# A change to a kernel

A Trainium2 kernel in raw Bass. Each change is traced through the code before it is run; then its result is given, and at the end why.

## The inputs

From the reference program:

~~~python
D_MODEL = 2048
BATCH = 1
SEQ = 256
DEPTH = 1
MIX_WIDTH = D_MODEL
POOL_WIDTH = MIX_WIDTH // 2
POOL_WINDOWS = (2, 4, 8, 16)
POOL_GROUP = POOL_WIDTH // len(POOL_WINDOWS)
ATTN_WIDTH = MIX_WIDTH - POOL_WIDTH
HEAD_DIM = 128
N_HEADS = ATTN_WIDTH // HEAD_DIM
DILATED_PATTERNS = ((128, 1), (512, 4), (2048, 16))
MAX_WINDOW = max(w for w, _ in DILATED_PATTERNS)
Q_BLOCK = 128
IN_WIDTH = POOL_WIDTH + 3 * ATTN_WIDTH
D_FF = 4 * D_MODEL
NORM_EPS = 1e-6
N_MEM = 256
D_MIX = D_MODEL
D_DELTA = D_MIX // 2
D_CONV = D_MIX - D_DELTA
DN_HEADS = 8
DN_HEAD_DIM = D_DELTA // DN_HEADS
DN_CONV_W = 4
DN_CHUNK = 64
CF_CONV_W = 31
XA_HEADS = 4
XA_HEAD_DIM = D_MODEL // XA_HEADS
D_FF_2 = 4 * D_MODEL
EPS = 1e-6
D_IN = 4 * D_DELTA + 2 * DN_HEADS + 2 * D_CONV
_drawn_inputs = setup_inputs
def setup_inputs(seed=0):
    out = dict(first_inputs(seed))
    for name, value in second_inputs(seed + 1).items():
        if name != "x":
            out[name + "_2"] = value
    return out
def setup_inputs(seed=0):
    import zlib
    import numpy as np
    out = dict(_drawn_inputs(seed))
    spreads = {}
    factors = {'norm_mix_g_2': 3.596,
     'dn_norm_g_2': 8.0,
     'cf_dw_b_2': 3.221,
     'cf_ln_g_2': 20.3,
     'cf_ln_b_2': 23.556,
     'norm_xa_g_2': 8.0,
     'norm_mem_g_2': 8.0,
     'norm_mlp_g_2': 12.62,
     'norm_final_g_2': 22.649}
    for name, (base, spread) in spreads.items():
        noise = np.random.default_rng([zlib.crc32(name.encode()), seed]).standard_normal(out[name].shape)
        drawn = base * np.exp(spread * noise) if base else spread * noise
        out[name] = __import__('jax').numpy.asarray(drawn.astype(out[name].dtype))
    for name, factor in factors.items():
        out[name] = (out[name] * factor).astype(out[name].dtype)
    return out
~~~

## The kernel

This version passes the check below. Parts that the changes do not touch are left out, as marked.

~~~python
from contextlib import ExitStack
import numpy as np
import concourse.bass as bass
from concourse import mybir
F32 = mybir.dt.float32
F32R = mybir.dt.float32r
ACT = mybir.ActivationFunctionType
ALU = mybir.AluOpType
AX_X = mybir.AxisListType.X
P = 128
T = 256
TT = T // P
D = 2048
KT = D // P
# ... lines 15 to 18 left out
COLS = 1024
BANK = 512
STEP = 2
NRAW = 5
NSPLIT = 3
AHEAD = 1
UPS = 4
UPT = BANK // P
# ... lines 27 to 40 left out
def shape_constants():
# ... lines 42 to 52 left out
    squares = np.stack([np.asarray(m, np.float32) for m in mats], 1)
# ... lines 54 to 64 left out
    return squares, alibi, np.ascontiguousarray(pool_t, np.float32)
class Own:
    def __init__(self, eng, sem):
        self.eng, self.sem, self.n = eng, sem, 0
    def mark(self, ins):
        self.n += 1
        ins.then_inc(self.sem, 1)
    def wait(self):
        self.eng.wait_ge(self.sem, self.n)
def build(nc, x, mem, vectors, squares, alibi, pool_avg, w_in, pool_w, pool_scale, w_out, w_up, w_down,
          final_g, w_in2, a_log, dt_bias, w_out2, wq, wk, wv, wo, w1, w2, final_g2, out):
    ctx = ExitStack()
    with ctx:
        def sem(name):
            return ctx.enter_context(nc.semaphore(name))
# ... lines 80 to 84 left out
        X = at("residual", [P, TT, D], 0)
        HX = at("stationary", [P, KT, 2, T], 16, F32R)
        HHI, HLO = HX[:, :, 0, :], HX[:, :, 1, :]
        RAW = at("weights_raw", [P, NRAW, STEP, COLS], 48)
        WLO = at("weights_lo", [P, NRAW, STEP, COLS], 48, F32R)
        WHI = at("weights_hi", [P, NSPLIT, STEP, COLS], 88, F32R)
        SQ = at("squares", [P, 11, P], 112)
        VEC = at("vectors", [P, 4, P], 117.5)
        VEC_RAW = at("vectors_raw", [P, 4, P], 121.5 + 84)
# ... lines 94 to 100 left out
        IDENT, TRI, SAME, NEGMASK, ONES = (SQ[:, n, :] for n in range(5))
# ... lines 102 to 177 left out
        BARAW = at("w_ba", [P, KT, NBA], slot(10) + 2)
        BAHI = at("w_ba_hi", [P, KT, NBA], slot(10) + 3, F32R)
        BALO = at("w_ba_lo", [P, KT, NBA], slot(10) + 4, F32R)
# ... lines 181 to 197 left out
        l2r = small("l2r", [P, 2, U16])
        osum = small("osum", [P, U16])
        orst = small("orst", [P, U16])
        KV = at("kv", [P, 4, TT, COLS], slot(1))
        V_0, K_0, K_1, V_1 = (KV[:, n] for n in range(4))
        KXT = at("kx_t", [P, KT, T], slot(8))
        QX = at("qx", [P, TT, D], slot(5))
        QXT = at("qx_t", [P, KT, T], slot(2))
        PX = at("probs", [P, 2, TT, T], slot(7))
        PXT = at("xprobs_t", [P, 2, TT, T], slot(7) + 4)
# ... lines 208 to 214 stand in the diff
        ba_landed = sem("ba_landed")
        gates_landed = sem("gates_landed")
        final_landed = sem("final_landed")
        mem_landed = sem("mem_landed")
        raw_landed = [sem(f"raw_landed{n}") for n in range(NRAW)]
        out_landed = sem("out_landed")
        hi_ready = sem("hi_ready")
        lo_ready = sem("lo_ready")
        w_used = sem("w_used")
        t0_done = sem("t0_done")
        out0 = sem("out0")
        out1 = sem("out1")
        vec_turned = sem("vec_turned")
        zeros_ready = sem("zeros_ready")
        first_landed = sem("first_landed")
        first_hi = sem("first_hi")
        first_lo = sem("first_lo")
# ... lines 232 to 238 left out
        vec_ready = sem("vec_ready")
# ... lines 240 to 243 left out
        ht_hi = sem("ht_hi")
        ht_lo = sem("ht_lo")
# ... lines 246 to 358 left out
        PS = D // (STEP * P)
# ... lines 360 to 362 left out
        HALF_STEPS = 4 * PS + 2 * (HK // STEP)
        UP_PASSES = HALF // BANK
        HALF_PASSES = UP_PASSES + 2
# ... lines 366 to 378 left out
        (H_IN, H_OUT, H_MLP, H_IN2, H_MEM, H_OUT2, H_XQ, H_XO, H_MLP2) = range(9)
        (N_IN, N_ATT, N_POOL, N_MLP, N_F1, N_IN2, N_MEM, N_XQ, N_MLP2, N_F2) = range(NORMS)
        G_IN, G_OUT, G_MLP, G_IN2, G_XQ, G_MEM, G_MLP2, G_F1 = 0, 16, 32, 48, 64, 80, 96, 112
        G_DN = P + CONV * QK_TILES + 3 * HEADS
        def gain(k):
            return VEC[:, k // P, k % P:k % P + 1]
        def rstd_of(n, t):
            return rstd[:, TT * n + t:TT * n + t + 1]
        def tap(j, c):
            return VEC[:, 1, j * QK_TILES + c:j * QK_TILES + c + 1]
        def dw_vec(n, c):
            k = CONV * QK_TILES + n * HEADS + c
            return VEC[:, 1, k:k + 1]
        def dw_tap(j, c):
            k = j * HEADS + c
            return VEC[:, 2 + k // 124, k % 124:k % 124 + 1]
        def blocks(w, j=STEP):
            return w.rearrange("(s j p) n -> s p j n", j=j, p=P)
# ... lines 397 to 404 stand in the diff
                sp.dma_start(RAW[:, s % NRAW], src).then_inc(raw_landed[s % NRAW], 16)
            def load_pass(s0, w, c0, first=0):
# ... lines 407 to 413 stand in the diff
                    sp.wait_ge(w_used, s - NRAW + 1)
                dst = RAW[:, s % NRAW].rearrange("p j (h c) -> p (j h) c", c=BANK)
                sp.dma_start(dst, src).then_inc(raw_landed[s % NRAW], 16)
            def load_mlp(s0, up, down):
                rows = down.rearrange("(h s j p) n -> h s p j n", h=2, j=STEP, p=P)
                for half in range(2):
                    h0 = s0 + half * HALF_STEPS
                    for p in range(UP_PASSES):
                        c0 = half * HALF + p * BANK
                        for k in range(UPS):
                            load_up(h0 + p * UPS + k, blocks(up, KT // UPS)[k, :, :, c0:c0 + BANK])
                    for d in range(2):
                        for k in range(HK // STEP):
                            load(h0 + 4 * PS + d * (HK // STEP) + k, rows[half, k, :, :, d * COLS:(d + 1) * COLS])
            first = blocks(w_in)[0, :, :, IN_COLS[0] * COLS:(IN_COLS[0] + 1) * COLS]
            sp.dma_start(RAW[:, 0, 0], first[:, 0]).then_inc(first_landed, 16)
            sp.dma_start(RAW[:, 0, 1], first[:, 1]).then_inc(raw_landed[0], 16)
            load_x(1)
            for n in range(4):
                for k in range(PS):
                    if (n, k) != (0, 0):
                        load(S_IN + n * PS + k, blocks(w_in)[k, :, :, IN_COLS[n] * COLS:(IN_COLS[n] + 1) * COLS])
# ... lines 436 to 441 stand in the diff
                load_pass(S_OUT + n * PS, w_out, n * COLS, PS // 2)
            load_mlp(S_MLP, w_up, w_down)
            for n in range(6):
                load_pass(S_IN2 + n * PS, w_in2, IN2_COLS[n])
            for n in range(4):
                load_pass(S_KV + n * PS, wk if n < 2 else wv, (n % 2) * COLS)
            for n in range(2):
                load_pass(S_OUT2 + n * PS, w_out2, n * COLS)
            for n in range(2):
                load_pass(S_Q + n * PS, wq, n * COLS)
# ... lines 452 to 454 left out
            for t in range(TT):
                sp.wait_ge(early_final, t + 1)
                sp.dma_start(out[t * P:(t + 1) * P, 0:COLS], X[:, t, 0:COLS]).then_inc(out_landed, 16)
            sp.wait_ge(out_landed, 16 * 2 * TT)
        @block.gpsimd
        def _(pool):
            own = Own(pool, pool_own)
            pool.memset(halves[:], -0.5).then_inc(halves_ready, 1)
            pool.wait_ge(hi_ready, NRAW)
# ... lines 464 to 469 left out
            def root(n, width, power=None, times=None):
                cols = slice(TT * n, TT * n + TT)
                power = halves[:, 0:TT] if power is None else power
                pool.wait_ge(sq_done, TT * (n + 1))
                own.mark(pool.tensor_scalar(ms[:, cols], ss[:, cols], 1.0 / width, EPS, ALU.mult, ALU.add))
                own.wait()
                pool.wait_ge(halves_ready, 2)
                last = pool.tensor_tensor(rstd[:, cols], ms[:, cols], power, ALU.pow)
                if times is not None:
                    own.mark(last)
                    own.wait()
                    last = pool.tensor_tensor(rstd[:, cols], rstd[:, cols], rstd[:, TT * times:TT * times + TT], ALU.mult)
# ... lines 482 to 493 left out
            pool.dma_start(out.rearrange("(t p) d -> p t d", p=P), X[:]).then_inc(parked, 16)
# ... lines 495 to 499 left out
            own.mark(pool.tensor_scalar(l2[:], l2[:], EPS, None, ALU.add))
            own.wait()
            for n in range(2):
                own.mark(pool.tensor_tensor(l2r[:, n, :], l2[:, n, :], halves[:, 0:U16], ALU.pow))
# ... lines 504 to 507 left out
            pool.wait_ge(turned, KT // 2 * (H_MEM + 1))
# ... lines 509 to 515 left out
            own.mark(pool.tensor_scalar(osum[:], osum[:], 1.0 / HD, EPS, ALU.mult, ALU.add))
# ... lines 517 to 519 left out
            pool.dma_start(X[:], out.rearrange("(t p) d -> p t d", p=P)).then_inc(x_back, 16)
# ... lines 521 to 525 left out
            for t in range(TT):
                pool.wait_ge(last_sq, t + 1)
                own.mark(pool.tensor_scalar(ss_part[:, t:t + 1], ss[:, TT * N_F2 + t:TT * N_F2 + t + 1], D * EPS, None, ALU.add))
            for t in range(TT):
                col = slice(TT * N_F2 + t, TT * N_F2 + t + 1)
                part = ss_part[:, t:t + 1]
                own.wait()
                pool.wait_ge(last_sq, TT + 2 * t + 1)
                own.mark(pool.tensor_tensor(part, part, ss_last[:, t, 0:1], ALU.add))
                own.wait()
                pool.wait_ge(last_sq, TT + 2 * t + 2)
                own.mark(pool.tensor_scalar(ms[:, col], ss_last[:, t, 1:2], part, 1.0 / D, ALU.add, ALU.mult))
                own.wait()
# ... lines 539 to 549 stand in the diff
            def turn_tiles(src, first, end, group):
                for k in range(first, end):
                    for t in range(TT):
                        b = 4 * group + (k % (KT // 2)) // 2
                        last = pe.transpose(ps[:, b, (k % 2) * T + t * P:(k % 2) * T + (t + 1) * P], src(k, t), IDENT)
                    if k % 2:
                        last.then_inc(turned, 1)
            def stationary(h, k=KT):
# ... lines 558 to 567 stand in the diff
                before = [n for n in range(p) if GROUPS[n] == group]
                for t, o_free in enumerate((out0, out1)):
                    if t and between:
                        between()
                    if first and before:
                        pe.wait_ge(o_free, before[-1] + 1)
# ... lines 574 to 583 stand in the diff
                            o = ps[:, 4 * group + 2 * t + c, :]
                            pe.matmul(o, xh, WHI[:, slot, j, c * BANK:(c + 1) * BANK], start=first and j == 0, stop=False)
                            pe.matmul(o, xh, WLO[:, low, j, c * BANK:(c + 1) * BANK], start=False, stop=False)
                        for c in range(2):
                            o = ps[:, 4 * group + 2 * t + c, :]
                            mm = pe.matmul(o, xl, WHI[:, slot, j, c * BANK:(c + 1) * BANK], start=False, stop=last and j == STEP - 1)
                    if last and t == 0:
# ... lines 591 to 596 stand in the diff
                    for j in range(STEP):
                        xh = hi[:, k + j, t * P:(t + 1) * P]
                        xl = lo[:, k + j, t * P:(t + 1) * P]
                        pe.matmul(o, xh, WHI[:, slot, j, c * BANK:(c + 1) * BANK], start=False, stop=False)
                        pe.matmul(o, xh, WLO[:, low, j, c * BANK:(c + 1) * BANK], start=False, stop=False)
                        mm = pe.matmul(o, xl, WHI[:, slot, j, c * BANK:(c + 1) * BANK], start=False, stop=j == STEP - 1)
                    mm.then_inc(last_done, 1)
            def gemm_pass(s0, p, during=None, h=None, turn_second=None):
                for k in range(PS):
                    if turn_second and k == 2:
                        pe.wait_ge(ht_lo, KT * h + KT // 2)
# ... lines 608 to 614 stand in the diff
            def first_pass(s0, p, h, src, during=None):
                turn8(src, 0, 1 - GROUPS[p])
                gemm_pass(s0, p, during, h, src)
            def up_step(s, k, p, arriving=None):
                pe.wait_ge(hi_ready, s + 1)
                slot, low, group = s % NSPLIT, s % NRAW, GROUPS[p]
                before = [n for n in range(p) if GROUPS[n] == group]
                nq = KT // UPS
                def both(c, q):
                    col = (q % 2) * BANK + c * P
                    return pe.matmul(ps[:, 4 * group + c, :], WHI[:, slot, q // 2, col:col + P], HX[:, nq * k + q, :, :].rearrange("p a t -> p (a t)"), start=(k, q) == (0, 0), stop=False)
                def low_part(c, q):
                    col = (q % 2) * BANK + c * P
                    return pe.matmul(ps[:, 4 * group + c, 0:T], WLO[:, low, q // 2, col:col + P], HX[:, nq * k + q, 0, :], start=False, stop=(k, q) == (UPS - 1, nq - 1))
                if k < UPS - 1:
                    for q in range(nq):
                        if arriving is not None:
# ... lines 632 to 636 left out
                        if q == 0:
                            pe.wait_ge(lo_ready, s + 1)
                        for c in range(UPT):
                            mm = low_part(c, q)
                else:
                    for n in range(2):
                        for q in range(nq):
                            if arriving is not None and n == 0:
# ... lines 645 to 647 left out
                        if n == 0:
                            pe.wait_ge(lo_ready, s + 1)
                        for q in range(nq):
                            for c in (2 * n, 2 * n + 1):
                                mm = low_part(c, q)
                        if n == 0:
                            mm.then_inc(t0_done, 1)
                mm.then_inc(w_used, 1)
            def mlp(m, s_m, p_m, h, while_last=None):
                pe.wait_ge(ht_lo, KT * h + KT // 2)
                for half in range(2):
                    s0, p0, a0 = s_m + half * HALF_STEPS, p_m + half * HALF_PASSES, 2 * UP_PASSES * m + UP_PASSES * half
                    for p in range(UP_PASSES):
                        for k in range(UPS):
                            if (half, p, k) == (0, 0, 1):
                                left(p0 - 1)
                                turn8(residual, 1, 1)
                            up_step(s0 + p * UPS + k, k, p0 + p, h if (half, p) == (0, 0) else None)
                    for d in range(2):
                        n = HK // STEP
                        if d == 0:
                            pe.wait_ge(at_hi, a0 + UP_PASSES - 1)
                            pe.wait_ge(at_lo, a0 + UP_PASSES - 1)
                        for k in range(n):
                            if d == 0 and k == n - 2:
                                pe.wait_ge(at_hi, a0 + UP_PASSES)
                                pe.wait_ge(at_lo, a0 + UP_PASSES)
                            if while_last and half and d and k == 4:
                                while_last()
                            step(s0 + UP_PASSES * UPS + d * n + k, AHI, ALO, STEP * k, p0 + UP_PASSES + d, k == 0, k == n - 1)
            def keep_busy(n):
                for _ in range(n):
# ... lines 680 to 691 stand in the diff
                    turn8(residual, 1, 1)
            def residual(k, t):
                return X[:, t, k * P:(k + 1) * P]
            def left(p):
# ... lines 696 to 704 stand in the diff
                    for t in range(TT):
                        last = pe.transpose(ps[:, 4 * group + c // 2, (c % 2) * T + t * P:(c % 2) * T + (t + 1) * P], src(c, t), IDENT)
                last.then_inc(done, 1)
            def during_wk_in(k, j):
                if (k, j) == (2, 0):
                    left(P_IN)
                    turn_rows(lambda h, t: Q_ROWS[:, t, h * HD:(h + 1) * HD], 0, qk_turned)
            def during_wv_in(k, j):
                if (k, j) == (2, 0):
                    left(P_IN + 1)
# ... lines 715 to 720 left out
            def turn_probs(h):
# ... lines 722 to 725 left out
                pe.transpose(ps[:, 2 + s, 0:P], S1[:, s, 0:P], IDENT)
                pe.transpose(ps[:, 2 + s, P:T], S1[:, s, P:T], IDENT)
                pe.transpose(ps[:, 2 + s, T:NS], S1[:, s, T:NS], IDENT).then_inc(probs_turned, 1)
# ... lines 729 to 778 left out
            def during_out_b(k, j):
                if (k, j) == (6, 0):
                    left(P_OUT)
                    turn8(residual, 0, 0)
            pe.wait_ge(ht_lo, KT * H_OUT + KT // 2)
            gemm_pass(S_OUT, P_OUT, during_out_a, H_OUT)
            gemm_pass(S_OUT + PS, P_OUT + 1, during_out_b)
            def turn_for_in2():
                left(P_IN2 - 2)
                turn8(residual, 0, 0)
            mlp(0, S_MLP, P_MLP, H_MLP, turn_for_in2)
            def turn_back(src, group, done):
                for t in range(TT):
                    for c in range(HEADS):
                        last = pe.transpose(ps[:, 4 * group + 2 * t + c // 4, (c % 4) * P:(c % 4 + 1) * P], src[:, c, t * P:(t + 1) * P], IDENT)
# ... lines 794 to 798 left out
            def during_q(k, j):
                if (k, j) == (2, 0):
                    left(P_IN2 - 1)
                    turn8(residual, 1, 1)
                elif (k, j) == (PS - 2, 0):
                    stationary(H_IN2)
                    pe.wait_ge(ba_split, 2)
                    for f in range(KT):
                        o = ps[0:NBA, 4, 0:T]
                        pe.matmul(o, BAHI[:, f, :], HHI[:, f, :], start=f == 0, stop=False)
                        pe.matmul(o, BALO[:, f, :], HHI[:, f, :], start=False, stop=False)
                        last = pe.matmul(o, BAHI[:, f, :], HLO[:, f, :], start=False, stop=f == KT - 1)
                    last.then_inc(ba_done, 1)
                elif (k, j) == (PS - 1, 0):
                    pe.wait_ge(ba_columns, 1)
                    for t in range(TT):
                        last = pe.transpose(ps[:, 5, t * NBA:(t + 1) * NBA], BAT[0:NBA, t * P:(t + 1) * P], IDENT[0:NBA, 0:NBA])
# ... lines 816 to 887 left out
            def during_gb(k, j):
                if (k, j) == (0, 1):
                    pe.wait_ge(gram_ready, 2)
                    pe.wait_ge(level0_ready, 1)
                    for u in range(U16):
                        last = pe.transpose(ps[:, 4 + u // 4, (u % 4) * P:(u % 4 + 1) * P], WL[:, u, :], IDENT)
# ... lines 894 to 905 left out
            def during_wk0(k, j):
                if j:
                    return
                if k == 3:
                    pe.wait_ge(ht_lo, KT * (H_MEM + 1))
# ... lines 911 to 927 left out
            def during_wk1(k, j):
# ... lines 929 to 932 left out
                rows = slice(r, r + CHUNK)
                if k % 2 == 0:
# ... lines 935 to 939 left out
                    other = slice(CHUNK - r, P - r)
                    for h in range(HEADS):
                        tokens = slice(t * P + r, t * P + r + CHUNK)
# ... lines 943 to 979 left out
            def during_out1(k, j):
# ... lines 981 to 986 left out
                elif (k, j) == (6, 0):
                    pe.wait_ge(kx_ready, 2)
                    turn8(residual, 0, 1)
            def during_wq0(k, j):
                if (k, j) == (2, 0):
                    left(P_OUT2 + 1)
                    turn8(residual, 1, 0)
            pe.wait_ge(ht_lo, KT * H_IN2 + KT // 2)
# ... lines 995 to 1012 left out
            pe.wait_ge(ht_lo, KT * H_OUT2 + KT // 2)
            gemm_pass(S_OUT2, P_OUT2, during_out0, H_OUT2)
            gemm_pass(S_OUT2 + PS, P_OUT2 + 1, during_out1)
            pe.wait_ge(ht_lo, KT * H_XQ + KT // 2)
# ... lines 1017 to 1023 left out
            def xturn(h, b0):
                pe.wait_ge(xprobs, h + 1)
                for k in range(TT):
                    for q in range(TT):
                        last = pe.transpose(ps[:, b0 + 2 + h % 2, k * T + q * P:k * T + (q + 1) * P], PX[:, h % 2, q, k * P:(k + 1) * P], IDENT)
# ... lines 1029 to 1072 left out
            def during_wo1(k, j):
                if (k, j) == (6, 0):
                    left(P_O)
                    turn8(residual, 0, 1)
            gemm_pass(S_Q + PS, P_Q + 1, during_wq1)
            pe.wait_ge(ht_lo, KT * H_XO + KT // 2)
# ... lines 1079 to 1082 left out
        def _(act):
            own = Own(act, act_own)
            def split_next(s):
# ... lines 1086 to 1091 left out
                act.activation(WHI[:, s % NSPLIT], RAW[:, s % NRAW], ACT.Copy).then_inc(hi_ready, 1)
# ... lines 1093 to 1095 left out
            def split_turned(h, g, half, group):
                split_tiles(h, g, KT // 2 * half, KT // 2 * (half + 1), group)
            def split_tiles(h, g, first, end, group):
                for k in range(first, end):
                    missing = HEADS // 2 if h > H_OUT2 else 0
                    act.wait_ge(turned, KT // 2 * h + k // 2 + 1 - missing)
                    v = ps[:, 4 * group + (k % 8) // 2, (k % 2) * T:(k % 2 + 1) * T]
                    if g is None:
                        act.activation(HHI[:, k, :], v, ACT.Copy).then_inc(ht_hi, 1)
                    else:
                        act.activation(HHI[:, k, :], v, ACT.Copy, scale=gain(g(k))).then_inc(ht_hi, 1)
            def left(s_end, p, t, dst, func=ACT.Copy, norm=None):
# ... lines 1108 to 1113 left out
                if norm is not None:
# ... lines 1115 to 1117 left out
            def ahead(s0):
                for k in range(AHEAD):
                    split_next(s0 + k)
            def mlp(m, s_m, p_m, norm, h, g_of):
                for half in range(2):
                    s0, p0 = s_m + half * HALF_STEPS, p_m + half * HALF_PASSES
                    a0 = 2 * UP_PASSES * m + UP_PASSES * half
                    def second_part(p):
                        g = 4 * GROUPS[p0 + p]
                        for n in range(2):
                            if n == 0:
                                act.wait_ge(t0_done, p0 + p + 1)
                            else:
                                act.wait_ge(w_used, s0 + (p + 1) * UPS)
# ... lines 1132 to 1137 left out
                    for k in range(AHEAD, HALF_STEPS + AHEAD):
                        split_next(s0 + k)
# ... lines 1140 to 1145 left out
                        elif half == 0 and k == 3:
                            act.wait_ge(out1, p_m)
                            squares_of(X, norm, MLP_JUNK)
                        elif m == 0 and half == 1 and k == HALF_STEPS - HK // STEP + 4:
                            split_turned(H_IN2, lambda k: G_IN2 + k, 0, 0)
                        elif m == 1 and half == 1 and k == HALF_STEPS - HK // STEP + 4:
                            for t, o in enumerate((out0, out1)):
                                act.wait_ge(o, p0 + UP_PASSES + 1)
                                act.activation(LAST[:, t, :], X[:, t, 0:COLS], ACT.Square,
                                               accum_out=ss[:, TT * N_F2 + t:TT * N_F2 + t + 1]).then_inc(last_sq, 1)
            def probs(h):
                s = h % 2
                act.wait_ge(max_ready, h + 1)
                act.activation(S1[:, s, 0:P], S1[:, s, 0:P], ACT.Exp, bias=nmax[:, s, 0:1], accum_out=den[:, h, 0:1])
                act.activation(S1[:, s, P:NS], S1[:, s, P:NS], ACT.Exp, bias=nmax[:, s, 1:2], accum_out=den[:, h, 1:2]).then_inc(probs_ready, 1)
            def turned_probs(h):
                s = h % 2
                act.wait_ge(probs_turned, h + 1)
# ... lines 1164 to 1174 stand in the diff
            act.activation(WHI[:, 0, 1], RAW[:, 0, 1], ACT.Copy).then_inc(hi_ready, 1)
            for n in range(4):
# ... lines 1177 to 1183 stand in the diff
                        for n_x in range(3):
                            act.wait_ge(x_landed[n_x], 32 if n_x == 2 else 16)
                        squares_of(X, N_IN)
                    elif n > 0 and k == 0:
                        left(S_IN + n * PS, P_IN + n - 1, 0, PROJ[:, IN_COLS[n - 1], 0, :], norm=N_IN)
                    elif n in (1, 2) and k == 3:
                        act.wait_ge(qk_turned, n)
                        dst, g = ((QT, 0), (KTT, 4))[n - 1]
                        act.activation(dst[:].rearrange("p h t -> p (h t)"), ps[:, g:g + 4, :].rearrange("p b n -> p (b n)"), ACT.Copy).then_inc((qt_ready, kt_ready)[n - 1], 1)
                    if n == 3 and 2 <= k < 2 + HEADS // 2:
# ... lines 1194 to 1247 left out
            for k in range(AHEAD, PS):
                split_next(S_IN2 + k)
                if k == 1:
                    act.wait_ge(out1, P_IN2)
                    squares_of(X, N_F1, ROWS)
                elif k == 2:
                    split_turned(H_IN2, lambda k: G_IN2 + k, 1, 1)
                elif k == 4:
                    act.wait_ge(x_final, TT)
                    squares_of(X, N_IN2)
# ... lines 1258 to 1357 left out
            for k in range(PS):
# ... lines 1359 to 1361 left out
                if k % 2 == 0:
                    n = k // 2
                    t, rows = n // 2, slice(CHUNK * (n % 2), CHUNK * (n % 2) + CHUNK)
                    other = slice(CHUNK - rows.start, P - rows.start)
# ... lines 1366 to 1393 left out
            for k in range(PS):
# ... lines 1395 to 1401 left out
                elif k == 3:
                    for c in range(HEADS):
# ... lines 1404 to 1407 left out
                        act.activation(HHI[:, HEADS + c, :], CS[:, c, :], ACT.Copy).then_inc(ht_hi, 1)
# ... lines 1409 to 1431 left out
            for n in range(2):
                for k in range(PS):
                    split_next(S_Q + n * PS + k)
                    if (n, k) == (0, 1):
                        act.wait_ge(out1, P_OUT2 + 2)
                        squares_of(X, N_XQ, QX)
# ... lines 1438 to 1471 left out
            def square_last(t, c):
                act.wait_ge(last_added, 2 * t + c + 1)
                act.activation(ps[:, 2 * t + c, :], X[:, t, COLS + c * BANK:COLS + (c + 1) * BANK], ACT.Square,
                               accum_out=ss_last[:, t, c:c + 1]).then_inc(last_sq, 1)
            def scale_early(t):
                act.wait_ge(last_rstd, t + 1)
                act.wait_ge(gained, TT)
                act.activation(X[:, t, 0:COLS], X[:, t, 0:COLS], ACT.Copy, scale=rstd_of(N_F2, t)).then_inc(early_final, 1)
# ... lines 1480 to 1489 left out
        def _(dve):
            own = Own(dve, dve_own)
            def split_next(s):
# ... lines 1493 to 1495 left out
                dve.wait_ge(hi_ready, s + 1)
                dve.tensor_tensor(WLO[:, s % NRAW], RAW[:, s % NRAW], WHI[:, s % NSPLIT].bitcast(F32), ALU.subtract).then_inc(lo_ready, 1)
            def split_turned(h, g, half, group):
                split_tiles(h, g, KT // 2 * half, KT // 2 * (half + 1), group)
            def split_tiles(h, g, first, end, group):
                for k in range(first, end):
                    dve.wait_ge(ht_hi, KT * h + k // 2 * 2 + 2)
                    v = ps[:, 4 * group + (k % 8) // 2, (k % 2) * T:(k % 2 + 1) * T]
                    if g is None:
                        dve.tensor_tensor(HLO[:, k, :], v, HHI[:, k, :].bitcast(F32), ALU.subtract).then_inc(ht_lo, 1)
                    else:
                        dve.scalar_tensor_tensor(HLO[:, k, :], v, gain(g(k)), HHI[:, k, :].bitcast(F32), ALU.mult, ALU.subtract).then_inc(ht_lo, 1)
            def left(s_end, p, dst, norm=None):
                dve.wait_ge(w_used, s_end)
                src = ps[:, 4 * GROUPS[p] + 2:4 * GROUPS[p] + 4, :].rearrange("p b n -> p (b n)")
                if norm is None:
# ... lines 1512 to 1515 left out
            def add_residual(s_end, p, c0):
                for t, o in enumerate((out0, out1)):
# ... lines 1518 to 1522 left out
                    v = X[:, t, c0:c0 + COLS]
                    dve.tensor_tensor(v, ps[:, g:g + 2, :].rearrange("p b n -> p (b n)"), v, ALU.add).then_inc(o, 1)
            def ahead(s0):
                for k in range(AHEAD):
                    split_next(s0 + k)
            def add_scaled(s_end, p, c0, norm):
                dve.wait_ge(rstd_ready, norm + 1)
                for t, o in enumerate((out0, out1)):
# ... lines 1531 to 1535 left out
                    v = X[:, t, c0:c0 + COLS]
# ... lines 1537 to 1540 left out
            def mlp(m, s_m, p_m, norm, h, g_of):
                for half in range(2):
                    s0, p0 = s_m + half * HALF_STEPS, p_m + half * HALF_PASSES
# ... lines 1544 to 1554 left out
                    for k in range(AHEAD, HALF_STEPS + AHEAD):
                        split_next(s0 + k)
# ... lines 1557 to 1561 left out
                            split_turned(h, lambda k: g_of + k, 1, 1)
                        elif k == HALF_STEPS // 2 + HK // STEP:
                            add_scaled(s0 + k, p0 + UP_PASSES, 0, norm)
                        elif m == 0 and half == 1 and k == HALF_STEPS - HK // STEP + 4:
                            split_turned(H_IN2, lambda k: G_IN2 + k, 0, 0)
                        elif m == 1 and half == 1 and k == HALF_STEPS - HK // STEP + 6:
                            dve.wait_ge(final_landed, 32)
                            dve.wait_ge(last_sq, TT)
                            for t in range(TT):
                                dve.tensor_tensor(X[:, t, 0:COLS], X[:, t, 0:COLS], GB[:, 0:COLS], ALU.mult).then_inc(gained, 1)
                        elif k == HALF_STEPS and (m, half) != (1, 1):
# ... lines 1573 to 1579 stand in the diff
            def biased(h):
                s = h % 2
                slope = 2.0 ** (-8.0 * (h + 1) / HEADS)
                own.wait()
                own.mark(dve.scalar_tensor_tensor(BIAS[:], ALIBI[:, 0, :], -slope, ALIBI[:, 1, :], ALU.mult, ALU.add))
                own.wait()
                dve.wait_ge(scored, h + 1)
                if h >= 2:
                    dve.wait_ge(probs_turned, h - 1)
                own.mark(dve.scalar_tensor_tensor(S1[:, s, :], ps[:, s, 0:NS], float(HD) ** -0.5, BIAS[:], ALU.mult, ALU.add))
                own.wait()
                own.mark(dve.tensor_reduce(nmax[:, s, 0:1], S1[:, s, 0:P], AX_X, ALU.max))
                own.mark(dve.tensor_reduce(nmax[:, s, 1:2], S1[:, s, P:NS], AX_X, ALU.max))
                own.wait()
                dve.tensor_scalar(nmax[:, s, :], nmax[:, s, :], -1.0, None, ALU.mult).then_inc(max_ready, 1)
            def weighted(h):
                s = h % 2
                dve.wait_ge(attended, h + 1)
                own.mark(dve.reciprocal(rden[:, s, :], den[:, h, :]))
                own.wait()
                for t in range(TT):
                    last = dve.tensor_scalar(Q_ROWS[:, t, h * HD:(h + 1) * HD], ps[:, 2 + s, t * P:(t + 1) * P], rden[:, s, t:t + 1], None, ALU.mult)
                last.then_inc(y_attn, 1)
            def normalised(n, rows):
                dve.wait_ge(rstd_ready, n + 1)
# ... lines 1605 to 1611 stand in the diff
            dve.tensor_tensor(WLO[:, 0, 1], RAW[:, 0, 1], WHI[:, 0, 1].bitcast(F32), ALU.subtract).then_inc(lo_ready, 1)
            for n in range(4):
# ... lines 1614 to 1622 stand in the diff
                        dve.wait_ge(tables_landed, 48)
                        for h in range(2 * k - 2, 2 * k):
                            biased(h)
                    if n == 3 and 2 <= k < 2 + HEADS // 2:
                        for h in range(2 * k - 4, 2 * k - 2):
                            weighted(h)
                    if (n, k) == (3, 6):
                        normalised(N_ATT, Q_ROWS)
                    elif (n, k) == (3, 7):
                        split_turned(H_OUT, lambda k: G_OUT + k, 0, 0)
# ... lines 1633 to 1653 left out
            def final(n, dst):
                dve.wait_ge(final_landed, 16)
                for t in range(TT):
                    dve.wait_ge(rstd_ready, n + 1)
                    dve.scalar_tensor_tensor(dst[:, t, :], X[:, t, :], rstd_of(n, t), GB[:], ALU.mult, ALU.mult).then_inc(x_final, 1)
# ... lines 1659 to 1662 left out
            def conv4_tap(n, j):
# ... lines 1664 to 1667 left out
                for c in range(HEADS):
# ... lines 1669 to 1675 left out
                    if j < CONV - 1:
                        own.mark(last)
# ... lines 1678 to 1704 left out
            def softplus_gate():
                dve.wait_ge(spe_ready, 1)
                own.mark(dve.tensor_scalar(sp_z[:], sp_e[:], 2.0, None, ALU.add))
                own.wait()
                own.mark(dve.reciprocal(sp_z[:], sp_z[:]))
                own.wait()
                own.mark(dve.tensor_tensor(sp_z[:], sp_z[:], sp_e[:], ALU.mult))
                own.wait()
                own.mark(dve.tensor_tensor(sp_q[:], sp_z[:], sp_z[:], ALU.mult))
                own.wait()
                own.mark(dve.tensor_scalar(sp_p[:], sp_q[:], 1.0 / (2 * LOG_TERMS - 1), None, ALU.mult))
                for n in range(LOG_TERMS - 2, 0, -1):
                    own.wait()
                    own.mark(dve.scalar_tensor_tensor(sp_p[:], sp_p[:], 1.0 / (2 * n + 1), sp_q[:], ALU.add, ALU.mult))
                own.wait()
                own.mark(dve.scalar_tensor_tensor(sp_p[:], sp_p[:], 1.0, sp_z[:], ALU.add, ALU.mult))
                own.mark(dve.tensor_scalar(adt[:], adt[:], 0.0, None, ALU.max))
                own.wait()
                own.mark(dve.scalar_tensor_tensor(sp_p[:], sp_p[:], 2.0, adt[:], ALU.mult, ALU.add))
# ... lines 1724 to 1728 left out
            eye = IDENT.unsqueeze(1).broadcast_to([P, U16, P])
            high_units = ps[:, 4:8, :].rearrange("p b (u c) -> p (b u) c", c=P)
            def mask(lv):
                return SQ[:, 5 + lv, :].unsqueeze(1).broadcast_to([P, U16, P])
            for k in range(AHEAD, PS):
# ... lines 1734 to 1736 left out
                elif k == 3:
                    dve.wait_ge(turned, KT // 2 * (H_IN2 + 1))
                    final(N_F1, X)
# ... lines 1740 to 1748 left out
            for k in range(PS):
                split_next(S_IN2 + PS + k)
                if k == 0:
# ... lines 1752 to 1754 left out
                    own.mark(dve.tensor_tensor(adt[:], ba[:, :, HEADS:NBA], dtb[:].unsqueeze(1).broadcast_to([P, TT, HEADS]), ALU.add))
# ... lines 1756 to 1792 left out
            for k in range(PS):
# ... lines 1794 to 1803 left out
                elif k == 3:
                    for u in range(U16):
                        last = dve.tensor_scalar(DIAG[:, u, :], IDENT, gcs[:, u // HEADS, u % HEADS:u % HEADS + 1], None, ALU.mult)
# ... lines 1807 to 1811 left out
                elif k == 5:
                    dve.wait_ge(rows_ready, 1)
                    dve.wait_ge(sq_landed, 16)
                    own.mark(dve.tensor_tensor(DEC[:], high_units, gcs[:].rearrange("p t h -> p (t h)").unsqueeze(2).broadcast_to([P, U16, P]), ALU.subtract))
# ... lines 1816 to 1860 left out
            for k in range(PS):
# ... lines 1862 to 1866 left out
                rows = slice(r, r + CHUNK)
# ... lines 1868 to 1871 left out
                else:
# ... lines 1873 to 1876 left out
                    if r:
                        dve.wait_ge(qs_ready, n + 1)
                        own.mark(dve.tensor_tensor(O[:, t], O[:, t], eg[:, t, :].unsqueeze(2).broadcast_to([P, HEADS, HD]), ALU.mult))
# ... lines 1880 to 1895 left out
            for k in range(PS):
# ... lines 1897 to 1906 left out
                elif k == 2:
# ... lines 1908 to 1910 left out
                    for t in range(TT):
                        last = dve.tensor_scalar(LN_DIAG[:, t, :], IDENT, LN_RSTD[:, t:t + 1], None, ALU.mult)
# ... lines 1913 to 1917 left out
                elif k == 3:
                    for c in range(HEADS):
                        dve.wait_ge(ht_hi, KT * H_OUT2 + HEADS + c + 1)
                        dve.tensor_tensor(HLO[:, HEADS + c, :], CS[:, c, :], HHI[:, HEADS + c, :].bitcast(F32), ALU.subtract).then_inc(ht_lo, 1)
# ... lines 1922 to 1929 left out
            def xmaxima(h, b0):
# ... lines 1931 to 1934 left out
                own.mark(dve.tensor_reduce(nmax[:, s, :], ps[:, b0 + s, :].rearrange("p (q k) -> p q k", q=TT), AX_X, ALU.max))
                own.wait()
                dve.tensor_scalar(nmax[:, s, :], nmax[:, s, :], -float(XHD) ** -0.5, None, ALU.mult).then_inc(xmax, 1)
            def xweighted(h, b0):
                s = h % 2
                dve.wait_ge(xatt, h + 1)
                own.mark(dve.reciprocal(rden[:, s, :], den[:, h, :]))
# ... lines 1942 to 1979 left out
            def add_last(t, c):
                dve.wait_ge(last_done, 2 * t + c + 1)
                v = X[:, t, COLS + c * BANK:COLS + (c + 1) * BANK]
                dve.scalar_tensor_tensor(v, ps[:, 4 * GROUPS[-1] + 2 * t + c, :], rstd_of(N_MLP2, t), v, ALU.mult, ALU.add).then_inc(last_added, 1)
            def gain_last(t):
                dve.wait_ge(last_added, 2 * t + 2)
                dve.tensor_tensor(LAST[:, t, :], X[:, t, COLS:D], GB[:, COLS:D], ALU.mult).then_inc(gained, 1)
# ... lines 1987 to 1998 left out
def kernel(**inputs):
# ... lines 2000 to 2009 left out
    vectors = _np.stack([
# ... lines 2011 to 2014 left out
    squares, alibi, pool_avg = shape_constants()
    feeds = {
        "x": a["x"][0], "mem": a["mem_2"][0], "vectors": vectors, "squares": squares, "alibi": alibi, "pool_avg": pool_avg,
# ... lines 2018 to 2033 left out
~~~

## The check

Each version is built for the chip and then run in the instruction-level simulator with its race detector on. The run must end, and the outputs must be finite and agree with the reference within bounds. A version can fail by a data race, a semaphore race, a deadlock, NaN or inf, wrong values, a read of memory that it has not written, or a refusal by the build. The simulator fills memory that was never written with NaN and refuses most reads of bytes that still belong to an earlier tile.

## Change 1, to the kernel above

~~~diff
--- before.py
+++ after.py
@@ -208,7 +208,7 @@
         ps = ctx.enter_context(nc.psum_tensor("ps", [P, 8, BANK], F32))
         x_landed = [sem(f"x_landed{n}") for n in range(3)]
         vec_landed = sem("vec_landed")
-        ident_landed = sem("ident_landed")
+        gains_landed = sem("gains_landed")
         sq_landed = sem("sq_landed")
         tables_landed = sem("tables_landed")
         pools_landed = sem("pools_landed")
@@ -397,8 +397,8 @@
         block = ctx.enter_context(nc.Block())
         @block.sync
         def _(sp):
-            sp.dma_start(VEC_RAW[:], vectors.rearrange("n r c -> r n c")).then_inc(vec_landed, 16)
-            sp.dma_start(SQ[:, 0, :], squares[:, 0, :]).then_inc(ident_landed, 16)
+            sp.dma_start(SQ[:, 0, :], squares[:, 0, :]).then_inc(gains_landed, 16)
+            sp.dma_start(VEC_RAW[:, 0, :], vectors[0]).then_inc(gains_landed, 16)
             def load(s, src):
                 if s >= NRAW:
                     sp.wait_ge(w_used, s - NRAW + 1)
@@ -407,7 +407,7 @@
                 for k in range(PS):
                     load(s0 + k, blocks(w)[(first + k) % PS, :, :, c0:c0 + COLS])
             def load_x(n):
-                cols = slice(n * BANK, (n + 1) * BANK)
+                cols = slice(T if n == 1 else n * BANK, (n + 1) * BANK)
                 sp.dma_start(X[:, :, cols], x.rearrange("(t p) d -> p t d", p=P)[:, :, cols]).then_inc(x_landed[min(n, 2)], 16)
             def load_up(s, src):
                 if s >= NRAW:
@@ -436,6 +436,8 @@
                     if (n, k) == (0, 1):
                         load_x(2)
                         load_x(3)
+                    elif (n, k) == (0, 2):
+                        sp.dma_start(VEC_RAW[:, 1:, :], vectors[1:].rearrange("n r c -> r n c")).then_inc(vec_landed, 16)
                     elif (n, k) == (0, NRAW - 1):
                         sp.dma_start(SQ[:, 1:, :], squares[:, 1:, :]).then_inc(sq_landed, 16)
             for n in range(2):
@@ -539,11 +541,13 @@
                 pool.tensor_tensor(rstd[:, col], ms[:, col], halves[:, 0:1], ALU.pow).then_inc(last_rstd, 1)
         @block.tensor
         def _(pe):
+            def gains_turn():
+                pe.wait_ge(gains_landed, 32)
+                pe.transpose(ps[:, 0, 0:P], VEC_RAW[:, 0, :], IDENT).then_inc(vec_turned, 1)
             def vec_turn():
                 pe.wait_ge(vec_landed, 16)
-                pe.wait_ge(ident_landed, 16)
-                for n in range(4):
-                    last = pe.transpose(ps[:, 0, n * P:(n + 1) * P], VEC_RAW[:, n, :], IDENT)
+                for n in range(1, 4):
+                    last = pe.transpose(ps[:, 7, n * P:(n + 1) * P], VEC_RAW[:, n, :], IDENT)
                 last.then_inc(vec_turned, 1)
             def turn8(src, half, group):
                 turn_tiles(src, KT // 2 * half, KT // 2 * (half + 1), group)
@@ -558,10 +562,7 @@
                 pe.wait_ge(ht_hi, KT * h + k)
                 pe.wait_ge(ht_lo, KT * h + k)
             def step(s, hi, lo, k, p, first, last, between=None):
-                if s == 0:
-                    pe.wait_ge(first_hi, 1)
-                    pe.wait_ge(first_lo, 1)
-                else:
+                if s > 0:
                     pe.wait_ge(hi_ready, s + 1)
                     pe.wait_ge(lo_ready, s + 1)
                 slot, low, group = s % NSPLIT, s % NRAW, GROUPS[p]
@@ -574,10 +575,10 @@
                     if s == S_END - 1:
                         last_quarters(hi, lo, k, slot, low, group, t)
                         continue
+                    if s == 0:
+                        mm = first_half(t)
+                        continue
                     for j in range(STEP):
-                        if (s, t, j) == (0, 0, 1):
-                            pe.wait_ge(hi_ready, 1)
-                            pe.wait_ge(lo_ready, 1)
                         xh = hi[:, k + j, t * P:(t + 1) * P]
                         xl = lo[:, k + j, t * P:(t + 1) * P]
                         for c in range(2):
@@ -591,6 +592,24 @@
                         mm.then_inc(t0_done, 1)
                 if s < S_END - 1:
                     mm.then_inc(w_used, 1)
+            def first_half(t):
+                for j in range(STEP):
+                    xh = HHI[:, j, t * P:(t + 1) * P]
+                    xl = HLO[:, j, t * P:(t + 1) * P]
+                    if t == 0:
+                        pe.wait_ge(ht_hi, j + 1)
+                        pe.wait_ge((first_hi, hi_ready)[j], 1)
+                    for c in range(2):
+                        pe.matmul(ps[:, 2 * t + c, :], xh, WHI[:, 0, j, c * BANK:(c + 1) * BANK], start=j == 0, stop=False)
+                    if t == 0:
+                        pe.wait_ge(ht_lo, j + 1)
+                    for c in range(2):
+                        pe.matmul(ps[:, 2 * t + c, :], xl, WHI[:, 0, j, c * BANK:(c + 1) * BANK], start=False, stop=False)
+                    if t == 0:
+                        pe.wait_ge((first_lo, lo_ready)[j], 1)
+                    for c in range(2):
+                        mm = pe.matmul(ps[:, 2 * t + c, :], xh, WLO[:, 0, j, c * BANK:(c + 1) * BANK], start=False, stop=False)
+                return mm
             def last_quarters(hi, lo, k, slot, low, group, t):
                 for c in range(2):
                     o = ps[:, 4 * group + 2 * t + c, :]
@@ -608,7 +627,7 @@
                         turn8(turn_second, 1, 1 - GROUPS[p])
                     if during:
                         during(k, 0)
-                    if h is not None:
+                    if h is not None and s0 + k > 0:
                         stationary(h, STEP * (k + 1))
                     step(s0 + k, HHI, HLO, STEP * k, p, k == 0, k == PS - 1,
                          between=(lambda k=k: during(k, 1)) if during else None)
@@ -680,12 +699,17 @@
                     pe.matmul(ps[:, 7, 0:T], ZEROS[:, 0:P], ZEROS[:], start=True, stop=True)
             pe.wait_ge(zeros_ready, 1)
             keep_busy(3)
-            vec_turn()
+            gains_turn()
             keep_busy(1)
             def during_wq_in(k, j):
-                if (k, j) == (1, 0):
+                if (k, j) == (0, 1):
                     pe.wait_ge(x_landed[1], 16)
-                    turn_tiles(residual, 4, 8, 1)
+                    turn_tiles(residual, STEP, 8, 1)
+                elif (k, j) == (6, 0):
+                    pe.wait_ge(ht_lo, KT * H_IN + KT)
+                    vec_turn()
+                elif (k, j) == (7, 1):
+                    pe.wait_ge(vec_ready, 2)
                 elif (k, j) == (2, 0):
                     pe.wait_ge(x_landed[2], 32)
                     pe.wait_ge(ht_lo, KT * H_IN + KT // 2)
@@ -696,9 +720,8 @@
                 pe.wait_ge(out0, p + 1)
                 pe.wait_ge(out1, p + 1)
             pe.wait_ge(x_landed[0], 16)
-            turn_tiles(residual, 0, 4, 1)
-            keep_busy(4)
-            pe.wait_ge(vec_ready, 1)
+            turn_tiles(residual, 0, STEP, 1)
+            keep_busy(2)
             gemm_pass(S_IN, P_IN, during_wq_in, H_IN)
             def turn_rows(src, group, done):
                 for c in range(HEADS):
@@ -1164,11 +1187,11 @@
                 if h >= 2:
                     act.wait_ge(attended, h - 1)
                 act.activation(PT1[:, s, :], ps[:, 2 + s, 0:NS], ACT.Copy).then_inc(pt_ready, 1)
-            act.dma_start(X[:, :, 0:BANK], x.rearrange("(t p) d -> p t d", p=P)[:, :, 0:BANK]).then_inc(x_landed[0], 16)
+            act.dma_start(X[:, :, 0:T], x.rearrange("(t p) d -> p t d", p=P)[:, :, 0:T]).then_inc(x_landed[0], 16)
             act.wait_ge(halves_ready, 1)
             act.activation(table_warm[:], halves[:, 0:1], ACT.Copy)
             act.wait_ge(vec_ready, 1)
-            split_tiles(H_IN, lambda k: G_IN + k, 0, 4, 1)
+            split_tiles(H_IN, lambda k: G_IN + k, 0, STEP, 1)
             act.wait_ge(first_landed, 16)
             act.activation(WHI[:, 0, 0], RAW[:, 0, 0], ACT.Copy).then_inc(first_hi, 1)
             act.wait_ge(raw_landed[0], 16)
@@ -1177,7 +1200,7 @@
                 for k in range(PS):
                     split_next(S_IN + n * PS + k)
                     if (n, k) == (0, 0):
-                        split_tiles(H_IN, lambda k: G_IN + k, 4, 8, 1)
+                        split_tiles(H_IN, lambda k: G_IN + k, STEP, 8, 1)
                     elif (n, k) == (0, 2):
                         split_turned(H_IN, lambda k: G_IN + k, 1, 1)
                     elif (n, k) == (0, 3):
@@ -1573,7 +1596,7 @@
                             add_scaled(s0 + k, p0 + UP_PASSES + 1, COLS, norm)
             dve.memset(ZEROS[:], 0.0).then_inc(zeros_ready, 1)
             dve.wait_ge(vec_turned, 1)
-            own.mark(dve.tensor_copy(VEC[:].rearrange("p n c -> p (n c)"), ps[:, 0, :]))
+            own.mark(dve.tensor_copy(VEC[:, 0, :], ps[:, 0, 0:P]))
             own.wait()
             dve.tensor_tensor(VEC[:, 0, G_IN2:G_IN2 + KT], VEC[:, 0, G_IN2:G_IN2 + KT], VEC[:, 0, G_F1:G_F1 + KT], ALU.mult).then_inc(vec_ready, 1)
             dve.wait_ge(vec_ready, 1)
@@ -1605,7 +1628,7 @@
                 for t in range(TT):
                     last = dve.tensor_scalar(rows[:, t, :], rows[:, t, :], rstd_of(n, t), None, ALU.mult)
                 last.then_inc(y_ready, 1)
-            split_tiles(H_IN, lambda k: G_IN + k, 0, 4, 1)
+            split_tiles(H_IN, lambda k: G_IN + k, 0, STEP, 1)
             dve.wait_ge(first_hi, 1)
             dve.tensor_tensor(WLO[:, 0, 0], RAW[:, 0, 0], WHI[:, 0, 0].bitcast(F32), ALU.subtract).then_inc(first_lo, 1)
             dve.wait_ge(hi_ready, 1)
@@ -1614,9 +1637,12 @@
                 for k in range(PS):
                     split_next(S_IN + n * PS + k)
                     if (n, k) == (0, 0):
-                        split_tiles(H_IN, lambda k: G_IN + k, 4, 8, 1)
+                        split_tiles(H_IN, lambda k: G_IN + k, STEP, 8, 1)
                     elif (n, k) == (0, 2):
                         split_turned(H_IN, lambda k: G_IN + k, 1, 1)
+                    elif (n, k) == (0, 5):
+                        dve.wait_ge(vec_turned, 2)
+                        dve.tensor_copy(VEC[:, 1:, :].rearrange("p n c -> p (n c)"), ps[:, 7, P:BANK]).then_inc(vec_ready, 1)
                     elif n > 0 and k == 0:
                         left(S_IN + n * PS, P_IN + n - 1, PROJ[:, IN_COLS[n - 1], 1, :], N_IN)
                     if n == 3 and 1 <= k < 1 + HEADS // 2:
~~~

### Trace

1. Hunks in order.
- `ident_landed` becomes `gains_landed`.
- SP first loads IDENT and `VEC_RAW[:, 0, :]`, both on `gains_landed`. Rows 1 to 3 move to `(0, 2)` on `vec_landed`.
- `load_x(1)` now covers columns 256:1024, and ACT's own load covers 0:256.
- PE: `gains_turn` writes bank 0 columns 0:128. `vec_turn` writes bank 7 columns 128:512.
- `step` for s = 0 calls `first_half`, with waits on `ht_hi`, `ht_lo`, `first_hi`, `first_lo`, `hi_ready` and `lo_ready`. `stationary` is skipped for s = 0.
- `during_wq_in` has new places (0,1), (6,0) and (7,1). The startup turns two tiles, not four.
- ACT and DVE split tiles 0:2, then 2:8.
- DVE copies row 0 of VEC early and rows 1:4 at (0,5), raising `vec_ready` to 2.

2. Loads and counts. `gains_landed` receives 16 + 16, and PE waits for 32, the full total of both. The DMA page of the Trainium skill warns that intermediate values say nothing about which bytes landed; 32 is the complete sum, so both sources are in. `vectors[0]` is [128,128] with r on partitions, the same as the old rearrangement. `vectors[1:]` gives [128,3,128] into `VEC_RAW[:, 1:, :]`. `vec_landed` gets 16 and is waited at 16.

3. X coverage. ACT loads 0:256 on `x_landed[0]`. `load_x(1)` has `slice(T, 1024)` on `x_landed[1]`. Loads 2 and 3 add 32 to `x_landed[2]`. Tiles 0 and 1 need columns 0:256, waited by `pe.wait_ge(x_landed[0], 16)`. Tiles 2 to 7 need 256:1024, waited at (0,1) by `x_landed[1]`. There is no gap, and no column is written twice. `squares_of` on ACT still waits for all three.

4. Bank 0 at the start. PE transposes into `ps[:, 0, 0:P]`; DVE waits `vec_turned` 1, copies exactly those 128 columns, waits on its own mark, multiplies, and raises `vec_ready` to 1. Could the first matmul, with start on bank 0, meet DVE's read? PE's first matmul waits `ht_hi >= 1`; ACT raises that only after `act.wait_ge(vec_ready, 1)`, which follows the copy. The removed `pe.wait_ge(vec_ready, 1)` is therefore replaced by a chain. `keep_busy` writes bank 7 only, with no reader yet.

5. Every gain in use before rows 1 to 3 are copied must lie in row 0. `G_F1 = 112` runs to 127 and the others on its line are lower, so `gain(k)` stays in row 0 for all the listed G_ bases below 128. Rows 1 to 3 hold `tap`, `dw_vec` and `dw_tap`, and the gain at `G_DN`.

6. `first_half(0)` by hand. For j = 0 it waits `ht_hi` 1 and `first_hi` 1, then xh·WHI into banks 0 and 1 with start True; it waits `ht_lo` 1 for xl·WHI; it waits `first_lo` 1 for xh·WLO. For j = 1 it waits `ht_hi` 2, `hi_ready` 1, `ht_lo` 2 and `lo_ready` 1, all with start False. The three products equal the old ones. t = 1 uses banks 2 and 3, start at j = 0, and PE has already passed every wait. Each `ht` increment covers both token halves, since v is T wide. `mm` is returned, and the tail `mm.then_inc(w_used, 1)` sits on the last matmul of t = 1. TensorE matmuls complete in order, so slot 0 is released properly.

7. Can the startup deadlock? ACT's tiles 0 and 1 need `turned >= 1`, raised by k = 1 of `turn_tiles(residual, 0, STEP, 1)`. DVE's need `ht_hi >= 2`. ACT then produces `first_hi` and `hi_ready`, DVE `first_lo` and `lo_ready`; none waits for the tiles 2:8. ACT's 2:8 loop waits `turned >= 2`, given by PE at (0,1) after `first_half(0)`, whose needs are already met. PE at k = 1 waits `stationary(h, 4)`, so 4 on both, supplied by that loop and DVE's. The startup runs through.

8. Bank conflicts of the moved turn. Tiles 0,1 are in bank 4; tiles 2 to 7 use `(k % 8)//2` = 1, 2, 3, so banks 5, 6, 7. At (0,1) PE writes 5, 6, 7 while DVE may still read 4. ACT reads bank 5 only after `turned` 2, and DVE reads it only after `ht_hi` 4, when ACT has read both of its tiles. At (2,0) PE waits `ht_lo` 8 before overwriting banks 4 to 7. No shared bank is touched at once.

9. Late `vec_turn`. At (6,0) PE waits `ht_lo >= 16`, so tiles 8 to 15 have been read by both engines (DVE's last increment follows `ht_hi` 16). Then bank 7 columns 128:512 are written. Does DVE's wait at (0,5) block something PE needs to get there? PE's step 5 needs `lo_ready >= 6`; DVE runs `split_next(5)` before blocking, so it is met. Step 6 comes after the transposes on PE. ACT does not wait on `vec_turned`. There is no cycle.

10. Release of bank 7. Pass 0 uses banks 0 to 3 (its turns sit hard-coded in group 1), and the next user of bank 7 would be a later pass. PE waits `vec_ready >= 2` at (7,1), and PS = 2048/256 = 8, so k = 7 exists and `between` calls it at t = 1. DVE's copy is 384 columns into 3·128 of VEC, fp32 both, one PSUM input. It increments `vec_ready`, as its predecessor did on the same engine, so values 1 and 2 are ordered.

11. Who reads VEC rows 1 to 3, and are they ordered? The convolution code is in the second block. `w_used` from step 7 follows PE's wait for `vec_ready` 2, and both ACT and DVE wait on `w_used` or outputs of later passes. That also covers DVE's own reads of its own write.

12. Lifetime of VEC_RAW. It sits at 205.5 KiB and is now live until step 6, not only at the start. GpSimd passes `pool.wait_ge(hi_ready, NRAW)` at 5, before that, and its following lines, with the addresses of what they may load, are left out. BALO may share the address, but belongs to the second block, far later. Whether a table lies over VEC_RAW is not visible; nothing printed puts one there. Remaining users of `ident_landed`, if any, are likewise unseen.

13. Weighing. No printed line yields a race, a cycle or a wrong product. The riskiest new access is DVE's bank 7 read at (0,5), closed by `pe.wait_ge(vec_ready, 2)` at (7,1), and before it by `pe.wait_ge(ht_lo, KT * H_IN + KT)`. The residual doubt is the longer life of VEC_RAW, which would show as a data race. The forecast is a pass.

Verdict before the run: it passes the check (chance of passing: 77 in 100).

### Result

The version passed the check.

## Why change 1 passed

A near version failed with a data race:

~~~text
RaceCondition: Single-core race (core 0)
READ(residual_49) without proper synchronization with prior op WRITE(residual_49) that updates x_landed1 to 16, but this READ only waited on x_landed1 >= 0. The prior op is SDMA packets on HWDGE queue of SP (qSPDynamicHW) engines 0,1,2,3,4,5,6,7,8,9,10,11,12,13,14,15 (#4 on engine 0).
Prior Instruction I-161 :  SP DMACopy out=[dt.float32@residual_49_set+256:[[4096, 128], [2048, 2], [1, 768]]] in=[dt.float32@in_x_set+256:[[2048, 128], [262144, 2], [1, 768]]] queue=qSPDynamicHW mode=Copy oob_is_err=True cce_op=AluOpType.bypass single_packet=False ant_dge_precooked=True  update:S[x_landed1]+=16
[cut]
~~~

From that version to this one:

~~~diff
--- before.py
+++ after.py
@@ -721,5 +721,5 @@
                 pe.wait_ge(out1, p + 1)
             pe.wait_ge(x_landed[0], 16)
-            turn_tiles(residual, 0, 4, 1)
+            turn_tiles(residual, 0, STEP, 1)
             keep_busy(2)
             gemm_pass(S_IN, P_IN, during_wq_in, H_IN)
~~~

The easiest break is a transpose that reads residual columns before their load has landed. `load_x(1)` now carries `cols = slice(T if n == 1 else n * BANK, (n + 1) * BANK)`, so columns 256 to 1023 arrive under `x_landed[1]`, and ACT's own load brings only 0 to 255 under `x_landed[0]`. After `pe.wait_ge(x_landed[0], 16)` PE may turn tiles 0 and 1 only. `turn_tiles(residual, 0, STEP, 1)` does that, and tiles 2 to 7 follow `pe.wait_ge(x_landed[1], 16)` at (0, 1).

The near version kept `turn_tiles(residual, 0, 4, 1)`. Its tiles 2 and 3 read columns 256 to 511. The message names that pair's write: `residual_49_set+256` with 768 elements per row, from the SP DMA that raises `x_landed1` to 16, against a read that "only waited on x_landed1 >= 0". The two versions differ in this one line. In the kernel before the change, four tiles were safe because ACT's load covered `0:BANK`, 512 columns.

The rule comes from the message and agrees with the Trainium skill's DMA page: data is known to have landed once that DMA's own semaphore has its full count, and here the wait on `x_landed[0]`, which ACT's load raises, orders nothing for SP's load. How the near version would behave on a chip was not run; stale or unwritten columns are likely.

The trace in hindsight. The forecast was right. Step 3 decided it: it matched tiles 0 and 1 to columns 0:256 and `x_landed[0]`, and tiles 2 to 7 to 256:1024 and `x_landed[1]`, which is the very boundary the near version crosses. One remark in step 8 is false, without harm: at (0, 1) DVE can no longer be reading bank 4, because `first_half(0)` has already waited for `ht_lo` 2, which DVE raises when it has split tiles 0 and 1. Steps 11 and 12 rested on left-out lines: the readers of the later vector rows, and what else may lie over `VEC_RAW`. Step 9 took from the partly unseen body of `split_next` that call 5 brings `lo_ready` to at least 6, and step 10 took pass 0's group, though `first_half` itself fixes banks 0 to 3. The pass settles for the simulator the longer life of `VEC_RAW` and any leftover use of `ident_landed`.

To carry over. When the columns of a load are divided differently among DMAs with separate semaphores, recompute for each early reader which columns it touches and check that it waits for the full count of every DMA that brings them.
